# A change to a kernel

A Trainium2 kernel in raw Bass. Each change is traced through the code before it is run; then its result is given, and at the end why.

## The inputs

From the reference program:

~~~python
D_MODEL = 2048
BATCH = 1
SEQ = 128
DEPTH = 1
DEC_BATCH = 1
DEC_SEQ = 128
PAST_LEN = 128
GRID_W = 64
GLA_W = D_MODEL // 2
CONV_W = D_MODEL - GLA_W
GLA_HEADS = 4
DV_HEAD = GLA_W // GLA_HEADS
DK_HEAD = DV_HEAD // 2
GLA_DK = GLA_HEADS * DK_HEAD
GATE_RANK = 16
GATE_TAU = 16.0
CHUNK = 64
CONV_K = 31
N_EXPERTS = 16
N_GROUPS = 4
EXPERTS_PER_GROUP = N_EXPERTS // N_GROUPS
TOP_K = 2
MOE_FF = D_MODEL // 2
EXPERT_BLOCK = 128
DEEPNORM_ALPHA = (2 * DEPTH) ** 0.25
DEEPNORM_BETA = (8 * DEPTH) ** -0.25
EPS = 1e-5
V_START = 2 * GLA_DK
V_END = V_START + GLA_W
SPLIT_POINTS = (GLA_DK, 2 * GLA_DK, V_END, V_END + GLA_W, V_END + GLA_W + GATE_RANK, V_END + GLA_W + 2 * GATE_RANK)
IN_COLS = SPLIT_POINTS[-1] + 2 * CONV_W
kernel_name = 'hybrid_gla_conformer_moe_diffusion_step'
~~~

The reference program's inputs, by name, type and shape:

~~~text
x_prompt: float32 [1, 128, 2048]
x_sample: float32 [1, 128, 2048]
state_gla: float32 [1, 1, 2, 4, 128, 256]
c: float32 [1, 2048]
c_ctx: float32 [2048]
w_mod: float32 [1, 2048, 12288]
b_mod: float32 [1, 12288]
w_in: float32 [1, 2048, 5152]
w_gate_up: float32 [1, 2, 16, 512]
b_gate: float32 [1, 2, 512]
gla_norm_g: float32 [1, 1024]
w_dw: float32 [1, 31, 1024]
b_dw: float32 [1, 1024]
conv_ln_g: float32 [1, 1024]
conv_ln_b: float32 [1, 1024]
w_out: float32 [1, 2048, 2048]
ln1_g: float32 [1, 2048]
ln1_b: float32 [1, 2048]
ln2_g: float32 [1, 2048]
ln2_b: float32 [1, 2048]
w_router: float32 [2048, 16]
b_router: float32 [16]
w_e_gate: float32 [1, 16, 2048, 1024]
w_e_up: float32 [1, 16, 2048, 1024]
w_e_down: float32 [1, 16, 1024, 2048]
~~~

## The kernel

This version passes the check below. Parts that the changes do not touch are left out, as marked.

~~~python
from contextlib import ExitStack
import concourse.bass as bass
from concourse import mybir
ALU = mybir.AluOpType
ACT = mybir.ActivationFunctionType
F32 = mybir.dt.float32
I32 = mybir.dt.int32
U32 = mybir.dt.uint32
AX = mybir.AxisListType
P = 128
G = 2
D = 2048
KT = D // P
BANK = 512
NQ = D // BANK
HEADS, DK, DV = 4, 128, 256
HALF = 64
CAP = 128
ONE, TWO = 32, 64
CONV_W = 1024
CC = CONV_W // P
TAPS, PAD = 31, 15
RANK = 16
NE, NGRP, PER = 16, 4, 4
FF = 1024
FT = FF // P
EPS = 1e-5
ALPHA = 2.0 ** 0.25
TAU = 16.0
QSCALE = DK ** -0.5
SLOTS = 8
DEEP = 12
UNIT = 2048
SEG_UNITS = KT
PASS_UNITS = 8
PASSES_IN = 5
PASS_COL = (4128, 3104, 0, 1024, 2048)
Z_COL = 3072
ZPARTS = 3
GATE_BANKS = {1: (1, 2), 0: (2, 3)}
U_BANKS = (5, 6, 0, 5)
BACK_BANKS = ((6, 0), (1, 0))
SUM_BANK = 4
H2T_BANKS = (0, 1, 2, 5)
STEP_UNITS = 24
PRE_UNITS = 6 * SEG_UNITS + (PASSES_IN + 2) * PASS_UNITS
SEG5_DVE = 8
PE_UNITS = PRE_UNITS - SEG_UNITS - SEG5_DVE
MAX_EXTRA = G * P * 2 // (CAP + 1)
NSTEP = NE + MAX_EXTRA
C_ID, C_INCF, C_RESTF, C_INCB, C_RESTB, C_BEFORE, C_ONES, C_IOTA, C_SEL = [P * i for i in range(9)]
C_SUM = C_SEL + 8 * P
C_KEY = C_SUM + 2
C_J = C_KEY + 32
C_EXP = C_J + 16 * MAX_EXTRA
C_OFF = C_EXP + NSTEP + 1
C_END = C_OFF + NSTEP + 1
def hybrid_step(nc, x_prompt, x_sample, state_gla, c, c_ctx, w_mod, b_mod, w_in, w_gate_up, b_gate,
# ... lines 59 to 61 left out
    with ExitStack() as ctx:
        def sb(name, shape, dt=F32):
            return ctx.enter_context(nc.sbuf_tensor(name, shape, dt))
        scratch = nc.dram_tensor("rows_scratch", (4, G, D), F32).ap()
        def sem(name):
            return ctx.enter_context(nc.semaphore(name))
        ps = [ctx.enter_context(nc.psum_tensor(f"bank{i}", [P, BANK], F32)) for i in range(8)]
        ring = sb("ring", [P, SLOTS, UNIT])
        xres = sb("xres", [P, G, D])
        hT = sb("hT", [P, KT, G * P])
# ... lines 72 to 86 left out
        def part(t, at, *dims):
            n = 1
            for d in dims:
                n *= d
            v = t[:, at:at + n]
            if len(dims) == 2:
                return v.rearrange("p (a b) -> p a b", a=dims[0])
            if len(dims) == 3:
                return v.rearrange("p (a b c) -> p a b c", a=dims[0], b=dims[1])
            return v
# ... lines 97 to 99 left out
        tapT = part(late, UNIT + 1536, CC, 32)
# ... lines 101 to 108 left out
        wz = part(arena, 0, KT, 32)
        zT = part(arena, 2048, 256)
        wgu = part(arena, 5120, 2, BANK)
        taprow = part(arena, 4096, 1024)
        posb = part(arena, 6144, D)
        rows = arena[0:88, 8192:8192 + P]
# ... lines 115 to 125 left out
        UW = P + 2 * PAD
# ... lines 127 to 134 left out
        XT = part(work, 0, KT, CAP)
# ... lines 136 to 149 left out
        ident = const[:, C_ID:C_ID + P]
        incl = [const[:, C_INCF:C_INCF + P], const[:, C_INCB:C_INCB + P]]
        rest = [const[:, C_RESTF:C_RESTF + P], const[:, C_RESTB:C_RESTB + P]]
        before = const[:, C_BEFORE:C_BEFORE + P]
# ... lines 154 to 157 left out
        def buffer(sl):
            if sl < SLOTS:
                return ring[:, sl, :]
            if sl < SLOTS + 2:
                return hT[:, KT // 2 * (sl - SLOTS):KT // 2 * (sl - SLOTS + 1), :].rearrange("p k t -> p (k t)")
            return late[:, UNIT * (sl - SLOTS - 2):UNIT * (sl - SLOTS - 1)]
        slot = [sem(f"slot{i}") for i in range(DEEP)]
        used = sem("weights_used")
        s_zero = sem("zeroed")
        s_const, s_rows, s_tap, s_wz, s_wgu, s_s0, s_wr, s_bmod, s_ln, s_lnb, s_ln2 = [
            sem(n) for n in ("const_in", "rows_in", "taps_in", "wz_in", "wgu_in", "s0_in", "router_in",
                             "bmod_in", "ln1_in", "ln1_bcast_in", "ln2_bcast_in")]
# ... lines 170 to 173 left out
        rows_ps, tap_ps, cond_rdy, tap_rdy, xpos = [sem(n) for n in (
            "rows_ps", "tap_ps", "cond_ready", "tap_ready", "pos_added")]
        xT_ps, xT_ev, part_ev, col_ps, bcol_rdy, col_rdy, h_dve, h_act = [sem(n) for n in (
            "xT_ps", "xT_evacuated", "modpart_evacuated", "modcol_ps", "bcol_ready", "modcol_ready",
            "h1_prompt", "h1_sample")]
# ... lines 179 to 181 left out
        z_ps, z_ev, gate_ps, gate_out, gate_rdy = [sem(n) for n in (
            "z_ps", "z_evacuated", "gate_ps", "gate_out", "gate_ready")]
# ... lines 184 to 208 left out
        wmod2, win2, wout2 = w_mod[0], w_in[0], w_out[0]
        def pass_bank(p, i):
            return (4 * p + i) % 7
        def pass_end(p):
            return 2 * SEG_UNITS + PASS_UNITS * (1 + p) + (0, 0, 0, PASS_UNITS - 1, PASS_UNITS)[p]
        def seg_slice(q):
            return slice(32 * q, 32 * q + 32)
        def for_steps(eng, one, two, four):
# ... lines 217 to 230 left out
        def _(sp):
            n = 0
            by_pe, by_dve = [], []
            def unit(dst, src, dve_unit=False):
                nonlocal n
                if n >= SLOTS:
                    if n - SLOTS in by_dve:
                        sp.wait_ge(g1_acc, G * (by_dve.index(n - SLOTS) + 1))
                    else:
                        sp.wait_ge(used, by_pe.index(n - SLOTS) + 1)
                (by_dve if dve_unit else by_pe).append(n)
                sp.dma_start(dst, src).then_inc(slot[n % SLOTS], 16)
                n += 1
            def segment(s, kts=range(KT)):
                for kt in kts:
                    unit(ring[:, n % SLOTS, :], wmod2[kt * P:(kt + 1) * P, s * D:(s + 1) * D],
                         s == 2 or s == 5 and kt < SEG5_DVE)
            def first_mod(qb):
                for s in range(2):
                    for u in range(4):
                        unit(ring[:, n % SLOTS, :].rearrange("p (i n) -> p i n", i=4),
                             wmod2[u * 512:(u + 1) * 512, s * D + qb * BANK:s * D + (qb + 1) * BANK]
                             .rearrange("(i p) n -> p i n", i=4))
            def wide_pass(w, col, us=range(PASS_UNITS), seg=None, kt0=0):
                for i, u in enumerate(us):
                    unit(ring[:, n % SLOTS, :].rearrange("p (i n) -> p i n", i=2),
                         w[u * 256:(u + 1) * 256, col:col + 1024].rearrange("(i p) n -> p i n", i=2))
                    if seg is not None:
                        segment(seg, [kt0 + i])
            first_mod(0)
            for qb in range(1, NQ):
                first_mod(qb)
                wide_pass(win2, PASS_COL[0], (2 * qb - 2, 2 * qb - 1))
            wide_pass(win2, PASS_COL[0], (6, 7))
            for p in range(1, PASSES_IN):
                wide_pass(win2, PASS_COL[p], seg=(None, 2, 2, 3, None)[p], kt0=8 * ((p - 1) % 2))
            segment(3, range(8, KT))
            segment(4)
            wide_pass(wout2, 0, seg=5)
            wide_pass(wout2, 1024)
            segment(5, range(SEG5_DVE, KT))
            def expert(t, e, first=False):
                for i in range(STEP_UNITS):
# ... lines 274 to 282 left out
                    if first and i < SLOTS:
                        sp.wait_ge(used, PE_UNITS + i - SLOTS + 1)
                    elif first and i == SLOTS:
                        sp.wait_ge(lg_ps, 2)
                    elif first and i == SLOTS + 2:
                        sp.wait_ge(g2_row, 32)
                    elif not first or i >= DEEP:
                        sp.wait_ge(used, t * STEP_UNITS + (PE_UNITS + i - DEEP + 1))
                    sp.dma_start(dst, src).then_inc(slot[sl], 16)
            for t in range(NE):
# ... lines 293 to 300 left out
        def _(pool):
            for t in (condT[:, :, :], modrow[:, :, :], lnrow[:, :, :], wgu, uT):
                nc.gpsimd.memset(t, 0.0).then_inc(s_zero, 1)
            nc.gpsimd.memset(zT, 1.0).then_inc(s_zero, 1)
            def gates(g):
                for d in range(2):
                    pool.wait_ge(gate_out, 4 * (1 - g) + 2 * d + 2)
                    nc.gpsimd.tensor_tensor(gg[:, g, d, :], gg[:, g, d, :], grelu[:, d, :], ALU.add).then_inc(gate_rdy, 1)
            def add_segment(s):
                pool.wait_ge(seg_out, 1)
                nc.gpsimd.tensor_tensor(modrow[:, s - 2, :], modrow[:, s - 2, :], segrow, ALU.add).then_inc(seg_add, 1)
# ... lines 312 to 329 left out
        def _(act):
            n = 0
            def link(ins):
                nonlocal n
                n += 1
                ins.then_inc(ach, 1)
                act.wait_ge(ach, n)
            r128 = lambda a: a.rearrange("(k p) -> k p", p=P)
            act.dma_start(rows[0:16, :], r128(c_ctx)).then_inc(s_cond, 16)
            act.dma_start(rows[16:32, :], r128(c[0])).then_inc(s_cond, 16)
            act.dma_start(ident, table[:, C_ID:C_ID + P]).then_inc(s_ident, 16)
            act.wait_ge(s_cond, 32)
            nc.scalar.activation(rows[0:32, :], rows[0:32, :], ACT.Silu).then_inc(silu_c, 1)
            act.dma_start(xres[:, 0, :], x_prompt[0]).then_inc(s_x[0], 16)
            act.dma_start(rows[32:40, :], r128(gla_norm_g[0])).then_inc(s_rows, 16)
            act.dma_start(rows[40:48, :], r128(conv_ln_g[0])).then_inc(s_rows, 16)
            act.dma_start(rows[48:56, :], r128(conv_ln_b[0])).then_inc(s_rows, 16)
            act.dma_start(rows[56:88, :], r128(b_mod[0, 0:2 * D])).then_inc(s_rows, 16)
            act.dma_start(const[:, C_SUM:C_SUM + 2], table[:, C_SUM:C_SUM + 2]).then_inc(s_sum, 16)
            act.dma_start(xres[:, 1, :], x_sample[0]).then_inc(s_x[1], 16)
            act.dma_start(posb, pos).then_inc(s_x[1], 16)
            act.wait_ge(xT_ev, 8)
            for kt in range(KT):
                q, j = divmod(kt, NQ)
                act.wait_ge(col_rdy, q + 1)
                nc.scalar.activation(hT[:, kt, P:2 * P], hT[:, kt, P:2 * P], ACT.Identity,
                                     bias=modcol[:, 0, q, j, 1:2], scale=modcol[:, 1, q, j, 1:2]).then_inc(h_act, 1)
            act.dma_start(wz, win2[:, Z_COL:Z_COL + 32].rearrange("(k p) n -> p k n", p=P)).then_inc(s_wz, 16)
            act.dma_start(const[:, P:C_SEL], table[:, P:C_SEL]).then_inc(s_const, 16)
            act.dma_start(const[:, C_SUM + 2:C_END], table[:, C_SUM + 2:C_END]).then_inc(s_const, 16)
            act.dma_start(taprow[0:TAPS, :], w_dw[0]).then_inc(s_tap, 16)
            act.dma_start(taprow[TAPS:TAPS + 1, :], b_dw).then_inc(s_tap, 16)
            act.wait_ge(s_zero, 6)
            mod_rows = b_mod[0].rearrange("(s q j) -> q s j", q=NQ, j=BANK)
# ... lines 364 to 368 left out
            for d in range(2):
                for r in range(ZPARTS):
                    at = 32 * r + RANK * d
                    act.dma_start(wgu[at:at + RANK, d, :], w_gate_up[0, d]).then_inc(s_wgu, 16)
            act.dma_start(wgu[32 * ZPARTS:32 * ZPARTS + 1, :, :], b_gate).then_inc(s_wgu, 16)
            def evac(p, dst, func):
                act.wait_ge(used, pass_end(p))
                for g in range(G):
                    for hf in range(2):
                        nc.scalar.activation(dst[:, g, hf * BANK:(hf + 1) * BANK],
                                             ps[pass_bank(p, 2 * g + hf)][:, :], func).then_inc(ev[p], 1)
            evac(0, sig, ACT.Sigmoid)
            act.dma_start(s0, state_gla[0, 0].rearrange("d h k v -> k d h v")).then_inc(s_s0, 16)
            w_pairs = w_router.rearrange("(r p i) e -> p i r e", p=P, i=2)
            for i in range(2):
                act.dma_start(wr[:, 8 * i:8 * i + 8, :], w_pairs[:, i]).then_inc(s_wr, 16)
            act.dma_start(br[:, :], b_router.partition_broadcast(P)).then_inc(s_wr, 16)
            act.wait_ge(z_ps, 1)
            nc.scalar.copy(zT[0:32 * ZPARTS, :], ps[6][0:32 * ZPARTS, 0:256]).then_inc(z_ev, 1)
            def gates(g, banks):
                if g == 0:
                    act.wait_ge(gate_rdy, 2)
                for d in range(2):
                    dst = gg[:, g, d, :]
                    act.wait_ge(gate_ps, 2 * (1 - g) + d + 1)
                    nc.scalar.activation(grelu[:, d, :], ps[banks[d]][:, :], ACT.Relu, scale=-1.0).then_inc(gate_out, 1)
                    link(nc.scalar.activation(dst, ps[banks[d]][:, :], ACT.Abs))
                    link(nc.scalar.activation(dst, dst, ACT.Exp, scale=-1.0))
                    nc.scalar.activation(dst, dst, ACT.Ln, bias=ones[:, 0:1]).then_inc(gate_out, 1)
# ... lines 398 to 400 left out
            evac(3, vv, ACT.Copy)
            act.wait_ge(used, pass_end(3) + 1)
            nc.scalar.copy(segrow, ps[7][:, :]).then_inc(seg_out, 1)
            for g in range(G):
                act.wait_ge(back_var, g + 1)
# ... lines 406 to 409 left out
            def keep(place, signal):
                for g in range(G):
                    act.dma_start(scratch[place, g].rearrange("(q j) -> q j", q=NQ),
                                  modrow[g:97 + g:32, place, :]).then_inc(signal, 16)
            def broadcast(dst, place, signal):
                for g in range(G):
                    act.dma_start(dst[:, g, :], scratch[place, g].partition_broadcast(P)).then_inc(signal, 16)
            act.wait_ge(g1_add, 1)
            keep(0, g1_row)
            for gi, g in enumerate((1, 0)):
# ... lines 420 to 432 left out
                if g == 1:
                    for i in range(G * CC):
                        cg, cc = divmod(i, CC)
                        act.wait_ge(cT_ps, i // 4 + 1)
                        nc.scalar.activation(hT[:, CC + cc, cg * P:(cg + 1) * P], ps[1][:, (i % 4) * P:(i % 4 + 1) * P],
                                             ACT.Silu, bias=gcol[:, 2, cc:cc + 1], scale=gcol[:, 1, cc:cc + 1]).then_inc(cT_ev, 1)
                if g == 0:
                    for i in range(4):
# ... lines 441 to 463 left out
            for g in range(G):
# ... lines 465 to 471 left out
                act.wait_ge(lgT_ps, g + 1)
                nc.scalar.copy(lgT[:, g, :], ps[4][:, g * P:(g + 1) * P]).then_inc(lgT_rdy, 1)
            act.wait_ge(h2_rdy, 2)
            act.dma_start(lng, ln1_g[0].partition_broadcast(P)).then_inc(s_lnb, 16)
# ... lines 476 to 491 left out
            def up_done(t):
                act.wait_ge(used, t * STEP_UNITS + (PE_UNITS + 16))
            def down_done(t):
                act.wait_ge(used, t * STEP_UNITS + (PE_UNITS + 24))
            def one(t):
                up_done(t)
                nc.scalar.copy(hs[:, 0, :], ps[0][:, :]).then_inc(bk_a, 1)
                act.wait_ge(bk_hTp, t * 2 + 1)
                nc.scalar.activation(hs[:, 1, 0:256], ps[2][:, 0:256], ACT.Silu).then_inc(bk_a, 1)
            def two(t):
                up_done(t)
                nc.scalar.activation(hs[:, 0, :], ps[0][:, :], ACT.Silu).then_inc(bk_a, 2)
                down_done(t)
                nc.scalar.copy(yf[:, 0:BANK], ps[1][:, :]).then_inc(bk_y, 2)
            def four(t):
                up_done(t)
                for hf in range(2):
                    nc.scalar.activation(hs[:, hf, :], ps[hf][:, :], ACT.Silu).then_inc(bk_a, 1)
                down_done(t)
                for q in range(2):
                    nc.scalar.copy(yf[:, q * BANK:(q + 1) * BANK], ps[2 + q][:, :]).then_inc(bk_y, 1)
            for_steps(act, one, two, four)
            for g in range(G):
# ... lines 515 to 525 left out
        def _(pe):
# ... lines 527 to 529 left out
            def arrive():
                pe.wait_ge(slot[n % SLOTS], 16 * (n // SLOTS + 1))
            pe.wait_ge(s_ident, 16)
            pe.wait_ge(silu_c, 1)
            tr(ps[7][:, 0:32], rows[0:32, :], ident[0:32, 0:32]).then_inc(cond_ps, 1)
            def seg_units(bank, kts, first=0, end=KT):
                nonlocal n
                for kt in kts:
                    arrive()
                    for q in range(NQ):
                        last = mm(ps[bank][seg_slice(q), :], condT[:, kt, :],
                                  ring[:, n % SLOTS, q * BANK:(q + 1) * BANK], start=(kt == first), stop=(kt == end - 1))
                    last.then_inc(used, 1)
                    n += 1
            def skip_unit():
                nonlocal n
                n += 1
            def first_mod(qb):
                nonlocal n
                for s in range(2):
                    if qb:
                        pe.wait_ge(part_ev, 2 * qb - 1 + s)
                    elif s:
                        x_transposed(0)
                    for u in range(4):
                        arrive()
                        for i in range(4):
                            last = mm(ps[4 + s][seg_slice(i), :], condT[:, 4 * u + i, :],
                                      ring[:, n % SLOTS, i * BANK:(i + 1) * BANK], start=(u == 0), stop=(u == 3))
                        last.then_inc(used, 1)
                        n += 1
            def x_transposed(g):
                if g == 0:
                    pe.wait_ge(s_x[0], 16)
                else:
                    pe.wait_ge(xpos, 1)
                for b in range(4):
                    if g:
                        pe.wait_ge(xT_ev, b + 1)
                    for i in range(4):
                        kt = 4 * b + i
                        last = tr(ps[b][:, i * P:(i + 1) * P], xres[:, g, kt * P:(kt + 1) * P], ident)
                    last.then_inc(xT_ps, 1)
            def mod_columns(qb):
                if qb:
                    pe.wait_ge(col_rdy, qb)
                for s in range(2):
                    pe.wait_ge(part_ev, 2 * qb + s + 1)
                    for j in range(NQ):
                        c0 = 8 * s + 2 * j
                        last = mm(ps[6][:, c0:c0 + 2], modpart[:, s, j * P:(j + 1) * P], const[:, C_SUM:C_SUM + 2],
                                  start=True, stop=True)
                last.then_inc(col_ps, 1)
            def wide_pass(bank, us=range(PASS_UNITS), before=None, after=None):
                nonlocal n
                for u in us:
                    arrive()
                    for i in range(2):
                        kt = 2 * u + i
                        for k in range(4):
                            if before and kt == 0:
                                before(k)
                            g, hf = divmod(k, 2)
                            last = mm(ps[bank[k]][:, :], hT[:, kt, g * P:(g + 1) * P],
                                      ring[:, n % SLOTS, i * 1024 + hf * BANK:i * 1024 + (hf + 1) * BANK],
                                      start=(kt == 0), stop=(kt == KT - 1))
                    last.then_inc(used, 1)
                    n += 1
                    if after:
                        after(u)
            pe.wait_ge(cond_rdy, 1)
            first_mod(0)
            x_transposed(1)
            pe.wait_ge(s_rows, 64)
            tr(ps[6][:, 0:88], rows[:, :], ident[0:88, 0:88]).then_inc(rows_ps, 1)
            pe.wait_ge(s_sum, 16)
            pe.wait_ge(bcol_rdy, 1)
            mod_columns(0)
            bank0 = [pass_bank(0, i) for i in range(4)]
            pe.wait_ge(xT_ev, 8)
            for qb in range(NQ):
                if qb < NQ - 1:
                    first_mod(qb + 1)
                pe.wait_ge(h_dve, 4 * qb + 4)
                pe.wait_ge(h_act, 4 * qb + 4)
                wide_pass(bank0, (2 * qb, 2 * qb + 1))
                if qb < NQ - 1:
                    mod_columns(qb + 1)
            pe.wait_ge(s_tap, 32)
            for cc in range(CC):
                last = tr(ps[7][:, cc * 32:cc * 32 + 32], taprow[0:32, cc * P:(cc + 1) * P], ident[0:32, 0:32])
            last.then_inc(tap_ps, 1)
            pe.wait_ge(s_const, 32)
            pe.wait_ge(s_wz, 16)
            pe.wait_ge(col_rdy, NQ)
            for kt in range(KT):
                last = mm(ps[6][seg_slice(kt % ZPARTS), 0:256], wz[:, kt, :], hT[:, kt, :], start=(kt < ZPARTS), stop=(kt >= KT - ZPARTS))
            last.then_inc(z_ps, 1)
            def gates(g, banks):
                for d in range(2):
                    mm(ps[banks[d]][:, :], zT[:, g * P:(g + 1) * P], wgu[:, d, :], start=True, stop=True).then_inc(gate_ps, 1)
            def u_transposed():
                pe.wait_ge(ev[1], 4)
                for i in range(G * CC):
                    g, cc = divmod(i, CC)
                    b = i // 4
                    if i == 12:
                        pe.wait_ge(uT_ev, 1)
                    last = tr(ps[U_BANKS[b]][:, (i % 4) * P:(i % 4 + 1) * P], uu[:, g, cc * P:(cc + 1) * P], ident)
                    if i % 4 == 3:
                        last.then_inc(uT_ps, 1)
            for p in range(1, PASSES_IN):
                def free_bank(k):
                    if p == 1 and k == 0:
                        pe.wait_ge(part_ev, 8)
                    if p == 1 and k == 2:
                        pe.wait_ge(z_ev, 1)
                    if p >= 2 and k == 0:
                        pe.wait_ge(ev[p - 2], 4)
                    if p == 2 and k == 0:
                        pe.wait_ge(gate_out, 4)
                    if p == 3 and k == 0:
                        pe.wait_ge(uT_ev, 4)
                    if p == 4 and k == 0:
                        pe.wait_ge(gate_out, 8)
                    if p == 4 and k == 2:
                        pe.wait_ge(g1_add, 1)
                    if k == 3:
                        pe.wait_ge(ev[p - 1], 1)
                def after(u):
                    s = 2 + (p - 1) // 2
                    if u == 0 and p == 3:
                        pe.wait_ge(tap_rdy, 2)
                    if p == 3:
                        seg_units(7, [u], end=8)
                    elif p < 3:
                        skip_unit()
                    if p == 3 and u == 4:
                        pe.wait_ge(g1_acc, G * SEG_UNITS)
                        pe.wait_ge(col_one, 1)
                        for g in range(G):
                            for q in range(NQ):
                                last = mm(ps[SUM_BANK][seg_slice(q), :], rt[:, g, :], segacc[:, g, q * BANK:(q + 1) * BANK],
                                          start=(g == 0), stop=(g == 1))
                        last.then_inc(g1_ps, 1)
                    if p == 1 and u == 2:
                        pe.wait_ge(ev[0], 4)
                        pe.wait_ge(z_ev, 1)
                        pe.wait_ge(s_wgu, 16 * (2 * ZPARTS + 1))
                        gates(1, GATE_BANKS[1])
                    if p == 2 and u == 1:
                        u_transposed()
                    if p == 4 and u in (4, 7):
                        g = (u - 4) // 3
                        if g == 0:
                            pe.wait_ge(ev[3], 4)
                            pe.wait_ge(conv_c, TAPS * CC)
                        else:
                            pe.wait_ge(back_ev, 1)
                        for cc in range(CC):
                            last = tr(ps[BACK_BANKS[g][cc // 4]][:, (cc % 4) * P:(cc % 4 + 1) * P], convacc[:, cc, g, :], ident)
                        last.then_inc(back_ps, 1)
                    if p == 3 and u == 1:
                        pe.wait_ge(ev[2], 4)
                        gates(0, GATE_BANKS[0])
# ... lines 695 to 714 left out
            def kv(g, chunk, signal):
                for h in range(HEADS):
                    for d in range(2):
                        r = slice(HALF * chunk[d], HALF * chunk[d] + HALF)
                        last = mm(ps[4 + 2 * d + h // 2][:, (h % 2) * DV:(h % 2 + 1) * DV],
                                  kdec[r, d, h * P:(h + 1) * P], vv[r, g, h * DV:(h + 1) * DV], start=True, stop=True)
                        if h % 2:
                            last.then_inc(signal, 1)
            def scores(gi, g):
                pe.wait_ge(a_rdy, 8 * (gi + 1))
                for d in range(2):
                    for h in range(HEADS):
                        last = mm(ps[2 + d][:, h * P:(h + 1) * P], kTt[:, d, h, :], qTt[:, d, h, :],
                                  start=True, stop=True)
                    last.then_inc(at_ps, 1)
                kv(g, (0, 1), kv_ps)
            def outputs(gi, g):
                pe.wait_ge(at_ev, 2 * (gi + 1))
                pe.wait_ge(kv_ev, 8 if gi == 0 else 12)
                if g == 1:
                    pe.wait_ge(s_s0, 16)
# ... lines 736 to 749 left out
            def conv_transposed(i):
                g = i // 2
                if i:
                    pe.wait_ge(cT_ev, 4 * i)
                for k in range(4):
                    cc = 4 * (i % 2) + k
                    last = tr(ps[1][:, k * P:(k + 1) * P], cn[:, g, cc * P:(cc + 1) * P], ident)
                last.then_inc(cT_ps, 1)
# ... lines 758 to 786 left out
            def h2_transposed(g):
                pe.wait_ge(h2_rdy, g + 1)
                for b in range(4):
                    if g:
                        pe.wait_ge((h2T_v, h2T_s)[b % 2], b // 2 + 1)
                    for i in range(4):
                        kt = 4 * b + i
                        last = tr(ps[H2T_BANKS[b]][:, i * P:(i + 1) * P], h2[:, g, kt * P:(kt + 1) * P], ident)
                    last.then_inc(h2T_ps, 1)
            def logits(g):
                if g == 0:
                    pe.wait_ge(s_wr, 48)
                pe.wait_ge(h2T_v, 2 * (g + 1))
                pe.wait_ge(h2T_s, 2 * (g + 1))
                for kt in range(KT):
                    last = mm(ps[4][seg_slice(kt % NQ), g * P:(g + 1) * P], wr_pairs[:, kt * NE:(kt + 2) * NE],
                              hT[:, kt, g * P:(g + 1) * P], start=(kt < NQ), stop=(kt >= KT - NQ))
                last.then_inc(lgT_ps, 1)
            def logits_folded(g):
                pe.wait_ge(quarters_rdy, 1)
                pe.wait_ge(lgT_rdy, g + 1)
                mm(ps[4][:, G * P + g * NE:G * P + (g + 1) * NE], lgT[:, g, :], quarters[:, :],
                   start=True, stop=True).then_inc(lg_ps, 1)
# ... lines 810 to 848 left out
            def unit_in(t, i):
                sl = i % DEEP
                pe.wait_ge(slot[sl], t * 32 + 16 * ((PRE_UNITS // SLOTS if sl < SLOTS else 0) + i // DEEP + 1))
            def gather_half(t, half):
                for kt in range(8 * half, 8 * half + 8):
                    for g in range(G):
                        last = mm(ps[4 + kt // 4][:, (kt % 4) * P:(kt % 4 + 1) * P],
                                  h2[:, g, kt * P:(kt + 1) * P], sel[:, g, :], start=(g == 0), stop=(g == 1))
                    if kt % 4 == 3:
                        last.then_inc(st_gath, 1)
            def up(t, rows, place):
                pe.wait_ge(st_xv, t * 4 + 4)
                for i in range(16):
# ... lines 862 to 871 left out
                    for k in range(2):
                        kt = 8 * k + i // 2
                        for hf in range(2):
                            bank, at, chains = place(i % 2, k, hf)
                            last = mm(ps[bank][at:at + rows, :], XT[:, kt, 0:rows],
                                      buffer(i % DEEP)[:, k * 1024 + hf * BANK:k * 1024 + (hf + 1) * BANK],
                                      start=(i < 2 and k < chains), stop=(i >= 14 and k >= 2 - chains))
                    last.then_inc(used, 1)
                pe.wait_ge(st_sel, t + 2)
            def down(t, rows, weights, place):
                pe.wait_ge(bk_hT, t * 2 + 2)
                for i in range(FT):
                    unit_in(t, 16 + i)
                    for q in range(NQ):
                        bank, at = place(q)
                        last = mm(ps[bank][at:at + rows, :], weights(i),
                                  buffer((16 + i) % DEEP)[:, q * BANK:(q + 1) * BANK],
                                  start=(i == 0), stop=(i == FT - 1))
                    last.then_inc(used, 1)
            def one(t):
                up(t, ONE, lambda s, k, hf: (s, 64 * k + 32 * hf, 2))
# ... lines 893 to 952 left out
        def _(dve):
            n = 0
            v = nc.vector
            def link(ins):
                nonlocal n
                n += 1
                ins.then_inc(dch, 1)
                dve.wait_ge(dch, n)
            link(v.memset(small[:, 63:64], EPS))
            dve.wait_ge(s_zero, 1)
            dve.wait_ge(cond_ps, 1)
            v.tensor_copy(condT[:, :, 0:2].rearrange("p k c -> p c k"),
                          ps[7][:, 0:32].rearrange("p (c k) -> p c k", c=2)).then_inc(cond_rdy, 1)
            def part_out(qb, s):
                dve.wait_ge(used, (10 * qb - 2 if qb else 0) + 4 * (s + 1))
                v.tensor_copy(modpart[:, s, :], ps[4 + s][:, :]).then_inc(part_ev, 1)
            def parts_out(qb):
                dve.wait_ge(col_ps, qb)
                for s in range(2):
                    part_out(qb, s)
            def x_out(g):
                if g:
                    dve.wait_ge(s_x[1], 32)
                    v.tensor_tensor(xres[:, 1, :], xres[:, 1, :], posb, ALU.add).then_inc(xpos, 1)
                for b in range(4):
                    dve.wait_ge(xT_ps, 4 * g + b + 1)
                    v.tensor_copy(hT[:, 4 * b:4 * b + 4, g * P:(g + 1) * P],
                                  ps[b][:, :].rearrange("p (k t) -> p k t", k=4)).then_inc(xT_ev, 1)
            part_out(0, 0)
            x_out(0)
            part_out(0, 1)
            x_out(1)
            dve.wait_ge(rows_ps, 1)
            v.tensor_copy(gcol[:, :, :], ps[6][:, 32:56].rearrange("p (a c) -> p a c", a=3)).then_inc(tap_rdy, 1)
            v.tensor_copy(bcol[:, 0], ps[6][:, 56:72].rearrange("p (a c) -> p a c", a=NQ))
            v.tensor_scalar(bcol[:, 1], ps[6][:, 72:88].rearrange("p (a c) -> p a c", a=NQ),
                            1.0, None, ALU.add).then_inc(bcol_rdy, 1)
            dve.wait_ge(bcol_rdy, 1)
            dve.wait_ge(xT_ev, 8)
            for qb in range(NQ):
                if qb:
                    parts_out(qb)
                dve.wait_ge(col_ps, qb + 1)
                v.tensor_tensor(modcol[:, :, qb], ps[6][:, 0:16].rearrange("p (s j c) -> p s j c", s=2, j=NQ),
                                bcol[:, :, qb].unsqueeze(3).broadcast_to([P, 2, NQ, G]), ALU.add).then_inc(col_rdy, 1)
                dve.wait_ge(col_rdy, qb + 1)
                for j in range(NQ):
                    kt = NQ * qb + j
                    v.tensor_scalar(hT[:, kt, 0:P], hT[:, kt, 0:P], modcol[:, 1, qb, j, 0:1], modcol[:, 0, qb, j, 0:1],
                                    ALU.mult, ALU.add).then_inc(h_dve, 1)
            link(v.memset(rt[:, 0:2, :], 0.0))
            link(v.memset(rt[:, 0, 0:1], 1.0))
            v.memset(rt[:, 1, 1:2], 1.0).then_inc(col_one, 1)
            dve.wait_ge(s_ident, 16)
            v.tensor_reduce(quarters[:, :], ident.rearrange("p (q r) -> p r q", q=NQ)[:, NE:2 * NE, :], AX.X, ALU.add).then_inc(quarters_rdy, 1)
            made = 0
            def seg_product(kt, first=2 * SEG_UNITS + PASS_UNITS, acc=segacc):
                nonlocal made
                unit = first + 2 * kt + 1
                dve.wait_ge(slot[unit % SLOTS], 16 * (unit // SLOTS + 1))
                w = ring[:, unit % SLOTS, :]
                for g in range(G):
                    if kt == 0:
                        last = v.tensor_scalar(acc[:, g, :], w, condT[:, kt, g:g + 1], None, ALU.mult)
                    else:
                        dve.wait_ge(g1_acc, made - 1)
                        last = v.scalar_tensor_tensor(acc[:, g, :], w, condT[:, kt, g:g + 1], acc[:, g, :],
                                                      ALU.mult, ALU.add)
                    last.then_inc(g1_acc, 1)
                    made += 1
            for kt in range(8):
                seg_product(kt)
            dve.wait_ge(tap_ps, 1)
            v.tensor_copy(tapT[:, :, :], ps[7][:, 0:256].rearrange("p (c k) -> p c k", c=CC)).then_inc(tap_rdy, 1)
            dve.wait_ge(used, pass_end(1))
            dve.wait_ge(xpos, 1)
            for i in range(4):
                g, hf = divmod(i, 2)
                dve.wait_ge(ev[0], i + 1)
                cs = slice(hf * BANK, (hf + 1) * BANK)
                v.tensor_tensor(uu[:, g, cs], ps[pass_bank(1, i)][:, :], sig[:, g, cs], ALU.mult).then_inc(ev[1], 1)
            seg_product(8)
            seg_product(9)
            for i in range(4):
                g = i // 2
                dve.wait_ge(uT_ps, i + 1)
                v.tensor_copy(uT[:, 4 * (i % 2):4 * (i % 2) + 4, g, PAD:PAD + P],
                              ps[U_BANKS[i]][:, :].rearrange("p (c t) -> p c t", c=4)).then_inc(uT_ev, 1)
            dve.wait_ge(uT_ev, 4)
            done = 0
            for c0 in range(0, CC, 2):
                for k in range(TAPS):
                    for cc in (c0, c0 + 1):
                        src = uT[:, cc, :, k:k + P]
                        if k == 0:
                            last = v.tensor_scalar(convacc[:, cc], src, tapT[:, cc, 0:1], tapT[:, cc, TAPS:TAPS + 1],
                                                   ALU.mult, ALU.add)
                        else:
                            dve.wait_ge(conv_c, done - 1)
# ... lines 1052 to 1073 left out
            def segment_in(s, bank, units):
                dve.wait_ge(used, units)
                v.tensor_tensor(modrow[:, s - 2, :], ps[bank][:, :], modrow[:, s - 2, :], ALU.add).then_inc(seg_dve, 1)
            def gla(gi, g):
# ... lines 1078 to 1141 left out
            def pairs(row):
                return row.rearrange("p (m i) -> p i m", i=2)
            def halves(row):
                return row.rearrange("p (i m) -> p i m", i=2)
            def evacuate(p, g):
                nonlocal n
                for hf in range(2):
                    q = 2 * p + hf
                    cs = slice(q * BANK, (q + 1) * BANK)
                    ins = v.tensor_tensor(g1b[:, g, cs], ps[4 * p + 2 * g + hf][:, :], g1b[:, g, cs], ALU.mult)
                    ins.then_inc(m_ev, 1)
                    dve.wait_ge(m_ev, 4 * p + 2 * g + hf + 1)
                    link(v.scalar_tensor_tensor(xres[:, g, cs], xres[:, g, cs], ALPHA, g1b[:, g, cs], ALU.mult, ALU.add))
                    v.bn_stats(stats[:, g, q, :], xres[:, g, cs]).then_inc(dch, 1)
                    n += 1
            dve.wait_ge(used, PE_UNITS - (SEG_UNITS - SEG5_DVE) - PASS_UNITS)
            evacuate(0, 0)
            evacuate(0, 1)
            for g in range(G):
                if g == 0:
                    dve.wait_ge(half_out, 1)
                else:
                    dve.wait_ge(used, PE_UNITS - (SEG_UNITS - SEG5_DVE))
                evacuate(1, g)
                dve.wait_ge(dch, n)
# ... lines 1167 to 1208 left out
            def best(src, mx, key, hot):
                link(v.tensor_reduce(mx, src, AX.X, ALU.max))
                link(v.tensor_tensor(key, src, b4(mx), ALU.is_equal))
                link(v.tensor_tensor(key, key, key4[:, 0:4 * mx.shape[1]].rearrange("p (a b) -> p a b", b=PER), ALU.mult))
                link(v.tensor_reduce(f8(3)[:, 0:mx.shape[1]], key, AX.X, ALU.max))
                link(v.tensor_tensor(hot, key, b4(f8(3)[:, 0:mx.shape[1]]), ALU.is_equal))
# ... lines 1215 to 1237 left out
            def prefix(a, b, width):
                sh = 1
                while sh < width:
                    link(v.tensor_copy(rt[:, b, 0:sh], rt[:, a, 0:sh]))
                    link(v.tensor_tensor(rt[:, b, sh:width], rt[:, a, sh:width], rt[:, a, 0:width - sh], ALU.add))
                    a, b, sh = b, a, 2 * sh
                return a
# ... lines 1245 to 1250 left out
            def extra_steps():
                link(v.tensor_scalar(ov, cnt, CAP + 0.5, None, ALU.is_gt))
                link(v.tensor_copy(rt[:, 11, 0:NE], ov))
                cum = rt[:, prefix(11, 12, NE), 0:NE]
                link(v.tensor_tensor(ex(0), jn(cum), jrow, ALU.is_le))
                link(v.tensor_reduce(exs(1), ex(0), AX.X, ALU.add))
                link(v.tensor_scalar(steps[:, 0, NE:NSTEP], exs(1), NE - 1.0, None, ALU.min))
                v.tensor_scalar(steps[:, 3, NE:NSTEP], exs(1), NE - 0.5, None, ALU.is_lt).then_inc(tab_rdy, 1)
            def select(t, e, place):
                for g in range(G):
                    v.tensor_scalar(sel[:, g, :], place, rt[:, 7, bass.ds(e + g * NE, 1)], None, ALU.is_equal)
                for g in range(G):
                    last = v.tensor_scalar(wsel[:, g, :], place, rt[:, 7, bass.ds(e + g * NE, 1)],
                                           rt[:, 5, bass.ds(e + g * NE, 1)], ALU.is_equal, ALU.mult)
                last.then_inc(st_sel, 1)
            def select_next(t):
                e = dve.value_load(steps[0:1, 0, bass.ds(t, 1)], min_val=0, max_val=NE - 1)
                at = dve.value_load(steps[0:1, 2, bass.ds(t, 1)], min_val=0, max_val=3 * P)
                select(t, e, places[:, bass.ds(at, P)])
            def gathered(t, half):
                for i in range(2 * half, 2 * half + 2):
                    dve.wait_ge(st_gath, t * 4 + (i + 1))
                    v.tensor_copy(XT[:, 4 * i:4 * i + 4, :],
                                  ps[4 + i][:, :].rearrange("p (k s) -> p k s", k=4)).then_inc(st_xv, 1)
            def weights_next(t):
                dve.wait_ge(st_wTp, t + 1)
                v.tensor_copy(wselT, ps[4][:, 0:256].rearrange("p (g t) -> p g t", g=G)).then_inc(st_wN, 1)
                select_next(t + 1)
            def add(t):
                for j in range(8):
                    g, q = divmod(j, 4)
                    cs = slice(q * BANK, (q + 1) * BANK)
                    dve.wait_ge(st_cmb, t * 8 + (j + 1))
                    v.tensor_tensor(xres[:, g, cs], ps[j][:, :], xres[:, g, cs], ALU.add).then_inc(st_add, 1)
# ... lines 1285 to 1315 left out
            def two(t):
                weights_next(t)
                dve.wait_ge(bk_a, t * 2 + 2)
                v.tensor_tensor(hh[:, 0, :], hs[:, 0, :], ps[1][:, :], ALU.mult).then_inc(bk_v, 2)
                gathered(t + 1, 0)
                dve.wait_ge(bk_hTp, t * 2 + 2)
                v.tensor_copy(hT8[:, 0:4, :], ps[2][:, :].rearrange("p (c s) -> p c s", c=4)).then_inc(bk_hT, 2)
                gathered(t + 1, 1)
                dve.wait_ge(used, t * STEP_UNITS + (PE_UNITS + 24))
                v.tensor_copy(yf[:, BANK:2 * BANK], ps[3][:, :]).then_inc(bk_y, 2)
                gain_add(t)
# ... lines 1327 to 1365 left out
_INS = ['x_prompt', 'x_sample', 'state_gla', 'c', 'c_ctx', 'w_mod', 'b_mod', 'w_in', 'w_gate_up', 'b_gate',
        'gla_norm_g', 'w_dw', 'b_dw', 'conv_ln_g', 'conv_ln_b', 'w_out', 'ln1_g', 'ln1_b', 'ln2_g', 'ln2_b',
        'w_router', 'b_router', 'w_e_gate', 'w_e_up', 'w_e_down']
_OUTS = [((1, 128, 2048), 'float32'), ((1, 128, 2048), 'float32'), ((1, 1, 2, 4, 128, 256), 'float32')]
def _constants():
# ... lines 1371 to 1386 left out
    t[:, C_KEY:C_KEY + 32] = np.tile([4, 3, 2, 1], 8)
# ... lines 1388 to 1398 left out
def kernel(**inputs):
# ... lines 1400 to 1406 left out
    for name, a in [(n, inputs[n]) for n in _INS] + [("table", table), ("pos", pos)]:
        a = _np.ascontiguousarray(a)
        arrays[f"in_{name}_dram"] = a
        args.append(nc.dram_tensor(f"in_{name}_dram", a.shape, _mybir.dt.from_np(a.dtype), kind="ExternalInput").ap())
    for i, (shape, dtype) in enumerate(_OUTS):
        dt = _mybir.dt.from_np(_np.dtype(dtype))
        args.append(nc.dram_tensor(f"out_{i}_dram", shape, dt, kind="ExternalOutput").ap())
# ... lines 1414 to 1417 left out
~~~

## The check

Each version is built for the chip and then run in the instruction-level simulator with its race detector on. The run must end, and the outputs must be finite and agree with the reference within bounds. A version can fail by a data race, a semaphore race, a deadlock, NaN or inf, wrong values, a read of memory that it has not written, or a refusal by the build. The simulator fills memory that was never written with NaN and refuses most reads of bytes that still belong to an earlier tile.

## Change 1, to the kernel above

~~~diff
--- before.py
+++ after.py
@@ -257,11 +257,10 @@
                          w[u * 256:(u + 1) * 256, col:col + 1024].rearrange("(i p) n -> p i n", i=2))
                     if seg is not None:
                         segment(seg, [kt0 + i])
-            first_mod(0)
-            for qb in range(1, NQ):
+            for qb in range(NQ):
                 first_mod(qb)
-                wide_pass(win2, PASS_COL[0], (2 * qb - 2, 2 * qb - 1))
-            wide_pass(win2, PASS_COL[0], (6, 7))
+                wide_pass(win2, PASS_COL[0], (2 * qb - 1, 2 * qb) if qb else (0,))
+            wide_pass(win2, PASS_COL[0], (7,))
             for p in range(1, PASSES_IN):
                 wide_pass(win2, PASS_COL[p], seg=(None, 2, 2, 3, None)[p], kt0=8 * ((p - 1) % 2))
             segment(3, range(8, KT))
@@ -383,8 +382,10 @@
             for i in range(2):
                 act.dma_start(wr[:, 8 * i:8 * i + 8, :], w_pairs[:, i]).then_inc(s_wr, 16)
             act.dma_start(br[:, :], b_router.partition_broadcast(P)).then_inc(s_wr, 16)
+            act.wait_ge(tap_ps, 1)
+            nc.scalar.copy(tapT[:, :, :], ps[7][:, 0:256].rearrange("p (c k) -> p c k", c=CC)).then_inc(tap_rdy, 1)
             act.wait_ge(z_ps, 1)
-            nc.scalar.copy(zT[0:32 * ZPARTS, :], ps[6][0:32 * ZPARTS, 0:256]).then_inc(z_ev, 1)
+            nc.scalar.copy(zT[0:32 * ZPARTS, :], ps[7][0:32 * ZPARTS, 256:512]).then_inc(z_ev, 1)
             def gates(g, banks):
                 if g == 0:
                     act.wait_ge(gate_rdy, 2)
@@ -558,6 +559,10 @@
                                       ring[:, n % SLOTS, i * BANK:(i + 1) * BANK], start=(u == 0), stop=(u == 3))
                         last.then_inc(used, 1)
                         n += 1
+                        if qb == 0 and s == 1 and u == 2:
+                            x_transposed(1)
+                            pe.wait_ge(s_rows, 64)
+                            tr(ps[6][:, 0:88], rows[:, :], ident[0:88, 0:88]).then_inc(rows_ps, 1)
             def x_transposed(g):
                 if g == 0:
                     pe.wait_ge(s_x[0], 16)
@@ -599,32 +604,32 @@
                         after(u)
             pe.wait_ge(cond_rdy, 1)
             first_mod(0)
-            x_transposed(1)
-            pe.wait_ge(s_rows, 64)
-            tr(ps[6][:, 0:88], rows[:, :], ident[0:88, 0:88]).then_inc(rows_ps, 1)
             pe.wait_ge(s_sum, 16)
             pe.wait_ge(bcol_rdy, 1)
             mod_columns(0)
             bank0 = [pass_bank(0, i) for i in range(4)]
             pe.wait_ge(xT_ev, 8)
             for qb in range(NQ):
+                pe.wait_ge(h_dve, 4 * qb + 4)
+                pe.wait_ge(h_act, 4 * qb + 4)
+                wide_pass(bank0, (2 * qb,))
                 if qb < NQ - 1:
                     first_mod(qb + 1)
-                pe.wait_ge(h_dve, 4 * qb + 4)
-                pe.wait_ge(h_act, 4 * qb + 4)
-                wide_pass(bank0, (2 * qb, 2 * qb + 1))
-                if qb < NQ - 1:
                     mod_columns(qb + 1)
-            pe.wait_ge(s_tap, 32)
-            for cc in range(CC):
-                last = tr(ps[7][:, cc * 32:cc * 32 + 32], taprow[0:32, cc * P:(cc + 1) * P], ident[0:32, 0:32])
-            last.then_inc(tap_ps, 1)
-            pe.wait_ge(s_const, 32)
-            pe.wait_ge(s_wz, 16)
-            pe.wait_ge(col_rdy, NQ)
-            for kt in range(KT):
-                last = mm(ps[6][seg_slice(kt % ZPARTS), 0:256], wz[:, kt, :], hT[:, kt, :], start=(kt < ZPARTS), stop=(kt >= KT - ZPARTS))
-            last.then_inc(z_ps, 1)
+                wide_pass(bank0, (2 * qb + 1,))
+            def taps_transposed():
+                pe.wait_ge(s_tap, 32)
+                for cc in range(CC):
+                    last = tr(ps[7][:, cc * 32:cc * 32 + 32], taprow[0:32, cc * P:(cc + 1) * P], ident[0:32, 0:32])
+                last.then_inc(tap_ps, 1)
+            def z_product():
+                pe.wait_ge(s_const, 32)
+                pe.wait_ge(s_wz, 16)
+                pe.wait_ge(tap_rdy, 2)
+                for kt in range(KT):
+                    last = mm(ps[7][seg_slice(kt % ZPARTS), 256:512], wz[:, kt, :], hT[:, kt, :],
+                              start=(kt < ZPARTS), stop=(kt >= KT - ZPARTS))
+                last.then_inc(z_ps, 1)
             def gates(g, banks):
                 for d in range(2):
                     mm(ps[banks[d]][:, :], zT[:, g * P:(g + 1) * P], wgu[:, d, :], start=True, stop=True).then_inc(gate_ps, 1)
@@ -642,8 +647,6 @@
                 def free_bank(k):
                     if p == 1 and k == 0:
                         pe.wait_ge(part_ev, 8)
-                    if p == 1 and k == 2:
-                        pe.wait_ge(z_ev, 1)
                     if p >= 2 and k == 0:
                         pe.wait_ge(ev[p - 2], 4)
                     if p == 2 and k == 0:
@@ -673,6 +676,10 @@
                                           start=(g == 0), stop=(g == 1))
                         last.then_inc(g1_ps, 1)
                     if p == 1 and u == 2:
+                        taps_transposed()
+                    if p == 1 and u == 4:
+                        z_product()
+                    if p == 1 and u == 5:
                         pe.wait_ge(ev[0], 4)
                         pe.wait_ge(z_ev, 1)
                         pe.wait_ge(s_wgu, 16 * (2 * ZPARTS + 1))
@@ -964,7 +971,7 @@
             v.tensor_copy(condT[:, :, 0:2].rearrange("p k c -> p c k"),
                           ps[7][:, 0:32].rearrange("p (c k) -> p c k", c=2)).then_inc(cond_rdy, 1)
             def part_out(qb, s):
-                dve.wait_ge(used, (10 * qb - 2 if qb else 0) + 4 * (s + 1))
+                dve.wait_ge(used, (10 * qb - 1 if qb else 0) + 4 * (s + 1))
                 v.tensor_copy(modpart[:, s, :], ps[4 + s][:, :]).then_inc(part_ev, 1)
             def parts_out(qb):
                 dve.wait_ge(col_ps, qb)
@@ -980,13 +987,13 @@
                                   ps[b][:, :].rearrange("p (k t) -> p k t", k=4)).then_inc(xT_ev, 1)
             part_out(0, 0)
             x_out(0)
-            part_out(0, 1)
             x_out(1)
             dve.wait_ge(rows_ps, 1)
             v.tensor_copy(gcol[:, :, :], ps[6][:, 32:56].rearrange("p (a c) -> p a c", a=3)).then_inc(tap_rdy, 1)
             v.tensor_copy(bcol[:, 0], ps[6][:, 56:72].rearrange("p (a c) -> p a c", a=NQ))
             v.tensor_scalar(bcol[:, 1], ps[6][:, 72:88].rearrange("p (a c) -> p a c", a=NQ),
                             1.0, None, ALU.add).then_inc(bcol_rdy, 1)
+            part_out(0, 1)
             dve.wait_ge(bcol_rdy, 1)
             dve.wait_ge(xT_ev, 8)
             for qb in range(NQ):
@@ -1022,8 +1029,6 @@
                     made += 1
             for kt in range(8):
                 seg_product(kt)
-            dve.wait_ge(tap_ps, 1)
-            v.tensor_copy(tapT[:, :, :], ps[7][:, 0:256].rearrange("p (c k) -> p c k", c=CC)).then_inc(tap_rdy, 1)
             dve.wait_ge(used, pass_end(1))
             dve.wait_ge(xpos, 1)
             for i in range(4):
@@ -1039,6 +1044,7 @@
                 v.tensor_copy(uT[:, 4 * (i % 2):4 * (i % 2) + 4, g, PAD:PAD + P],
                               ps[U_BANKS[i]][:, :].rearrange("p (c t) -> p c t", c=4)).then_inc(uT_ev, 1)
             dve.wait_ge(uT_ev, 4)
+            dve.wait_ge(tap_rdy, 2)
             done = 0
             for c0 in range(0, CC, 2):
                 for k in range(TAPS):
~~~

### Trace

1. Hunks in order.
 - SP: the pass-0 order becomes first_mod(0), unit 0, first_mod(1), units 1 and 2, and so on, with unit 7 last (`ring`, `slot`, `used`).
 - ACT: it gains `wait_ge(tap_ps, 1)` and the copy of `ps[7][:, 0:256]` into `tapT`, incrementing `tap_rdy`. The z copy now reads `ps[7][0:96, 256:512]`.
 - PE first_mod: after s=1, u=2 of qb=0 it runs x_transposed(1) and the `rows` transpose into bank 6.
 - PE pass-0 loop: one wide unit comes before first_mod(qb+1) and one after mod_columns(qb+1). Taps and z become functions, z goes to bank 7, and its `col_rdy` wait becomes `tap_rdy` 2.
 - PE pass 1: the `z_ev` wait at k=2 is gone. Taps run at u=2, z at u=4, gates(1) at u=5.
 - DVE: the `used` formula changes, part_out(0,1) moves later, the tapT copy is removed, and `wait_ge(tap_rdy, 2)` precedes the convolution.

2. Do SP and PE still agree on unit order? SP: fm0, w0, fm1, w1, w2, fm2, w3, w4, fm3, w5, w6, w7. PE: fm0; qb=0 gives w0, fm1, w1; qb=1 gives w2, fm2, w3; qb=2 gives w4, fm3, w5; qb=3 gives w6, w7. The lists are identical and total 32 + 8 = 40 units. Ring indices, `16 * (n // SLOTS + 1)` and `by_pe.index` stay valid, since taps and z do not touch `n`.

3. DVE thresholds. `used` is 8 after fm0 and 9 after w0. It is 13 and 17 at the halves of fm1, 19 after w2, 23 and 27 in fm2, 29 after w4, 33 and 37 in fm3, and 40 at the end. The formula `10 * qb - 1 + 4 * (s + 1)` gives 13, 17; 23, 27; 33, 37. For qb=0 it gives 4 and 8. All are exact, and `pass_end(0)` = 40 still holds.

4. Can the start phase deadlock? PE: four units (used=4), x_transposed(0), three units, then x_transposed(1) needing `xpos` 1. DVE: part_out(0,0) needs used 4, x_out(0) needs `xT_ps` 1..4, then x_out(1) raises `xpos` once `s_x[1]` is 32. With part_out(0,1) left in its old place, DVE would wait for used 8 while PE waits for `xpos`. The move to after `bcol_rdy` removes that cycle. PE then issues the `rows` transpose (`s_rows` comes from ACT DMAs with only `s_cond` before them) and u=3, reaching used 8, and part_out(0,1) proceeds. The first eight ring units need no release.

5. Does the interruption damage bank 5's open accumulation? x_transposed(1) writes banks 0..3 and the rows transpose writes bank 6. The Trainium skill's PSUM page confines the clearing of written bits to the bank and quadrants of the output, so bank 5 keeps its sums. Each bank b is guarded by `xT_ev` b+1. `x_transposed` is defined later in the body but before first_mod is called.

6. Bank 6 at start: DVE reads it for gcol and bcol, and mod_columns(0) waits `bcol_rdy` 1 plus `part_ev` 1 and 2. first_mod(1) waits `part_ev` 1 for bank 4 and 2 for bank 5, matching the evacuation order. For modpart, DVE waits `col_ps` qb before overwriting.

7. Pass-0 loop waits. At qb=0, `h_dve` 4 and `h_act` 4 need only col_ps 1, already issued. w0 reads kt 0, 1 and w1 reads 2, 3, covered by those waits. At qb=1 the need is 8, supplied by mod_columns(1), issued before w1. At qb=3 the need is 16, supplied by mod_columns(3), issued in trip 2. No cycle. mod_columns(qb+1) waits `col_rdy` qb+1 before rewriting bank 6.

8. Does dropping the k=2 wait expose bank 6 in pass 1? Pass 1 uses banks 4, 5, 6, 0. The last reader of bank 6 is DVE's modcol at qb=3, with `col_rdy` 4. DVE waits that value before issuing the last four h products, and PE waited `h_dve` 16 before w6. z no longer uses bank 6. Closed by `pe.wait_ge(h_dve, 4 * qb + 4)`. Bank 4 and bank 5 are closed by `part_ev` 8, bank 0 by `ev[0]` 1.

9. Bank 7. Its first content was read by DVE before `cond_rdy`. Taps fill columns 0:256 and ACT reads them. z could collide with that read in the same bank, but `pe.wait_ge(tap_rdy, 2)` stands before the first z matmul. Increment 1 is DVE's gcol copy, 2 is ACT's copy. Might ACT's increment come first? PE passed `bcol_rdy` 1, raised by a later DVE instruction on a strict FIFO queue, before any tap transpose, so the order is fixed. Each printed wait on `tap_rdy` asks for the total 2.

10. z values: kt 0, 1, 2 start quadrants 0, 1, 2, and kt 13, 14, 15 stop 1, 2, 0. A start clears only bits of its own quadrant, and tap data has already been copied. Output columns 256:512 fit one bank. ACT reads fp32 PSUM at `[0:96, 256:512]`, a legal operand, after `z_ps`. Next use of bank 7 is seg_units in p=3. PE took `z_ev` 1 in p=1, u=5, so it is ordered.

11. ACT queue: evac(0) needs used 40, already reached when pass 1 begins. The DMAs after it have no compute waits. Then `tap_ps` arrives after u=2, `z_ps` after u=4. PE needs `ev[0]` 1 at k=3, `tap_rdy` 2 at u=4 and `z_ev` at u=5, each produced by ACT in that order. The DMAs for taps, wz and const were issued earlier on ACT. No cycle. DVE in seg_product(0..7) does not gate any of these.

12. Longer lifetimes of wz and taprow: might something reuse the arena? `uu` is written after used >= `pass_end(1)` = 48, and PE reaches 48 after z at u=4. gg and grelu writes follow `gate_ps`, issued after z. evac(0), s0 and router loads were not ordered after z before either. Placements are partly left out, but the printed timing exposes no new overlap.

13. tapT: the writer is now ACT, and the reader is the DVE convolution behind `dve.wait_ge(tap_rdy, 2)`. Earlier modpart reads finish on PE before the taps. The ALU scalars `tapT[:, cc, 0:1]` therefore see written data. What shares `late` near column 3584 is left out. tapT has to coexist with segacc, sig and uu in either version.

14. Pass 2: banks 1, 2, 3, 4. gates(1) at u=5 uses banks 1 and 2 after `ev[0]` 4, and p=2 waits `gate_out` 4. U_BANKS follow `ev[1]` 4. Unchanged and sufficient. Hidden pool lines are not judged.

15. Weighing: order, counts, banks and semaphore totals all close. The riskiest new access is the z product in bank 7 beside ACT's tap read, closed by `pe.wait_ge(tap_rdy, 2)`. Next is the unguarded-looking bank 6 in pass 1, closed by `h_dve` 16. The forecast is a pass, with residual doubt only over aliases in the omitted allocations.

Verdict before the run: it passes the check (chance of passing: 86 in 100).

### Result

The version passed the check. It also gave the right result on a Trainium2 chip.

## Why change 1 passed

A near version failed with a data race:

~~~text
PsumBankConflict: PSUM bank conflict (core 0): DVE READ(bank7) and the earlier PE WRITE(bank7) both use PSUM bank 7, partitions 0-31, and nothing orders them: the earlier instruction is PE instruction #322 and engine DVE is only synchronized with PE instructions through #298.
Prior Instruction I-2112 :  PE Matmult out=[dt.float32@bank7_set+256:[[512, 32], [1, 256]]] in=[dt.float32@hT_set+3840:[[4096, 128], [1, 256]], dt.float32@arena_set+480:[[10240, 128], [1, 32]]] start_tensor_calc=False stop_tensor_calc=True tile_size=(128, 32) tile_position=(0, 0)  update:S[z_ps]++1
[cut]
~~~

From that version to this one:

~~~diff
--- before.py
+++ after.py
@@ -383,4 +383,6 @@
                 act.dma_start(wr[:, 8 * i:8 * i + 8, :], w_pairs[:, i]).then_inc(s_wr, 16)
             act.dma_start(br[:, :], b_router.partition_broadcast(P)).then_inc(s_wr, 16)
+            act.wait_ge(tap_ps, 1)
+            nc.scalar.copy(tapT[:, :, :], ps[7][:, 0:256].rearrange("p (c k) -> p c k", c=CC)).then_inc(tap_rdy, 1)
             act.wait_ge(z_ps, 1)
             nc.scalar.copy(zT[0:32 * ZPARTS, :], ps[7][0:32 * ZPARTS, 256:512]).then_inc(z_ev, 1)
@@ -624,4 +626,5 @@
                 pe.wait_ge(s_const, 32)
                 pe.wait_ge(s_wz, 16)
+                pe.wait_ge(tap_rdy, 2)
                 for kt in range(KT):
                     last = mm(ps[7][seg_slice(kt % ZPARTS), 256:512], wz[:, kt, :], hT[:, kt, :],
@@ -673,5 +676,5 @@
                                           start=(g == 0), stop=(g == 1))
                         last.then_inc(g1_ps, 1)
-                    if p == 1 and u == 3:
+                    if p == 1 and u == 2:
                         taps_transposed()
                     if p == 1 and u == 4:
@@ -1027,6 +1030,4 @@
             for kt in range(8):
                 seg_product(kt)
-            dve.wait_ge(tap_ps, 1)
-            v.tensor_copy(tapT[:, :, :], ps[7][:, 0:256].rearrange("p (c k) -> p c k", c=CC)).then_inc(tap_rdy, 1)
             dve.wait_ge(used, pass_end(1))
             dve.wait_ge(xpos, 1)
@@ -1044,4 +1045,5 @@
                               ps[U_BANKS[i]][:, :].rearrange("p (c t) -> p c t", c=4)).then_inc(uT_ev, 1)
             dve.wait_ge(uT_ev, 4)
+            dve.wait_ge(tap_rdy, 2)
             done = 0
             for c0 in range(0, CC, 2):
~~~

The weak place is bank 7. The tap transposes fill columns 0:256 and z is written to columns 256:512. Different columns do not help: the Trainium skill's PSUM page says two engines on one bank and quadrant collide even at disjoint columns, so accesses must be ordered by bank and quadrant.

Here the tap reader is ACT's `nc.scalar.copy(tapT[:, :, :], ps[7][:, 0:256]...)`, and `pe.wait_ge(tap_rdy, 2)` holds the first z matmul until that copy ends. The first `tap_rdy` increment, DVE's `gcol` copy, is already in: PE passed `bcol_rdy`, which a later DVE instruction raises.

The near version lacked that wait. DVE copied the taps after eight `seg_product` calls, knowing only `tap_ps`. The message names a PE write that updates `z_ps` at `bank7_set+256` against a DVE read of bank 7, likely the `tapT` copy. Its numbers fit: 322 - 298 = 24, the 8 matmuls of unit u=4 plus 16 for z, so #298 is likely the last tap transpose. Moving the copy to ACT also keeps the new wait from stalling PE behind DVE's segment products, and `dve.wait_ge(tap_rdy, 2)` then orders the convolution's reads of `tapT`.

The trace in hindsight. The forecast was right. Step 9 decided it: it asked whether z could collide with the tap read in bank 7 and closed this with `pe.wait_ge(tap_rdy, 2)`, including which increment comes first. Recounted: used 13, 17; 23, 27; 33, 37, the total of 40 units, and `pass_end(1)` = 48. Steps 12 and 13 rest partly on left-out allocations of `arena` and `late`; the simulator pass settles that no alias fails there in the simulator, and the chip's right result agrees with it.

To carry over. When a product is moved into a PSUM bank that another engine still evacuates, look for a wait on that evacuation's completion before the first matmul there; disjoint columns, and the evacuating engine's wait on the earlier transpose's own signal, do not order that matmul after the evacuation.
